# Transformer encoder step: gated linear attention, latent attention, convolutional FFN

A Trainium2 kernel in Tile, and a series of changes to it. Each change is traced through the code, then its result is given.

The kernel keeps activations feature-major, as sixteen [128, 544] tiles holding 512 prompt and 32 sample tokens, and splits each into a high and a low float32r part so that `mm3` sums three products in PSUM. After the input normalisation, latent attention runs over four head pairs, interleaved with the projections of the first recurrent heads. The eight recurrent heads then run as `levels` (seven doubling block sizes) and `finish`, with results parked in the DRAM tiles `cat_dr` or, for the last head, kept in SBUF. The output projection, a layer norm, the gated convolutional feed-forward and a last layer norm follow, with PSUM pairs drawn from `psm` and `psA`. The framework derives all semaphores from tile accesses, and a tile's slot returns to its tag when the last accessor of that tile is done.

## The inputs

The reference program's inputs, by name, type and shape:

~~~text
x_prompt: float32 [1, 512, 2048]
x_sample: float32 [1, 32, 2048]
cache_kv_latent: float32 [1, 1, 128, 256]
cache_k_rope: float32 [1, 1, 128, 64]
state_hgrn: float32 [1, 1, 8, 128, 128]
cache_ffn_conv: float32 [1, 1, 2, 5632]
lb_param: float32 [2, 1024]
ln_in_g: float32 [2048]
ln_in_b: float32 [2048]
w_in: float32 [1, 2048, 4928]
hgrn_norm_g: float32 [1, 1024]
q_a_g: float32 [1, 512]
w_q_b: float32 [1, 512, 1536]
kv_a_g: float32 [1, 256]
w_kv_b: float32 [1, 256, 2048]
w_out: float32 [1, 2048, 2048]
ln1_g: float32 [1, 2048]
ln1_b: float32 [1, 2048]
w_ffn_up: float32 [1, 2048, 5632]
w_ffn_gate: float32 [1, 2048, 5632]
conv_w: float32 [1, 3, 5632]
conv_b: float32 [1, 5632]
w_ffn_down: float32 [1, 5632, 2048]
ln2_g: float32 [1, 2048]
ln2_b: float32 [1, 2048]
~~~

## The kernel

This version passes the check below.

~~~python
from contextlib import ExitStack
import concourse.bass as bass
import concourse.tile as tile
from concourse import bass_utils, mybir
from concourse._compat import with_exitstack
F32 = mybir.dt.float32
R = mybir.dt.float32r
I32 = mybir.dt.int32
AF = mybir.ActivationFunctionType
ALU = mybir.AluOpType
AX = mybir.AxisListType
PSUM = bass.MemoryType.PSUM
P = 128
D = 2048
KD = D // P
TP = 512
TS = 32
T = TP + TS
HT = T // 2
PAST = 128
NK = TP + PAST + TS
HEADS = 8
D_IN = 4928
F_FF = 5632
NF = F_FF // P
ALPHA = 2.0 ** 0.25
LN_EPS = 1e-5
RMS_EPS = 1e-6
SCALE = 192 ** -0.5
C_LNIN_G, C_LNIN_B, C_LN1_G, C_LN1_B, C_LN2_G, C_LN2_B = (16 * i for i in range(6))
C_HG = 96
C_QAG = 104
C_KVG = 108
C_LBA = 110
C_LBB = 118
C_CW0, C_CW1, C_CW2, C_CB = (126 + NF * i for i in range(4))
C_HIST = 126 + 4 * NF
N_PAR = C_HIST + 4 * NF
TOK = [(0, 128), (128, 256), (256, 384), (384, 512), (416, 544)]
CAT_ORDER = list(range(8, 16)) + list(range(8))
LEVELS = [1, 2, 4, 8, 16, 32, 64]
@with_exitstack
def tile_encoder_step(ctx, tc, xp, xs, w_in, w_q_b, w_kv_b, w_out, w_up, w_gate, w_down,
                      par_d, latp_d, krp_d, st_d, ident_d, cos_d, sin_d, amask_d, hmask_d,
                      y_d, lat_d, kr_d, stp_d, sts_d, conv_d):
    nc = tc.nc
    V, A, G, PE = nc.vector, nc.scalar, nc.gpsimd, nc.tensor
    const = ctx.enter_context(tc.tile_pool(name="const", bufs=1))
    wp = ctx.enter_context(tc.tile_pool(name="wp", bufs=3))
    ap = ctx.enter_context(tc.tile_pool(name="ap", bufs=KD))
    dram = ctx.enter_context(tc.tile_pool(name="dram", bufs=1, space=bass.MemoryType.DRAM))
    h0_dr = [dram.tile([P, T], F32, name=f"h0d{k}", tag=f"h0d{k}") for k in range(KD)]
    cat_dr = [dram.tile([P, 2, T], F32, name=f"catd{k}", tag=f"catd{k}") for k in range(KD // 2)]
    par = const.tile([P, N_PAR], F32, name="par")
    ident = const.tile([P, P], F32, name="ident")
    ones = const.tile([P, 1], F32, name="ones")
    nhalf = const.tile([P, 5], F32, name="nhalf")
    lb = const.tile([P, 8], F32, name="lb")
    oml = const.tile([P, 8], F32, name="oml")
    def col(c):
        return par[:, c:c + 1]
    def halves(x):
        return x.rearrange("p (j c) -> p j c", j=2)
    def load_raw(src, kc, ncols):
        raw = wp.tile([P, 1024], F32, name="raw", tag="raw")
        rv = raw[:, :kc * ncols].rearrange("p (k c) -> p k c", k=kc)
        nc.sync.dma_start(rv, src)
        return rv
    def split_w(rv, kc, ncols, views=None):
        wh = wp.tile([P, 1024], R, name="wh", tag="wh")
        wl = wp.tile([P, 1024], R, name="wl", tag="wl")
        hv = wh[:, :kc * ncols].rearrange("p (k c) -> p k c", k=kc)
        lv = wl[:, :kc * ncols].rearrange("p (k c) -> p k c", k=kc)
        for src, dst in (views or [(lambda t: t, lambda t: t)]):
            A.activation(dst(hv), src(rv), AF.Copy)
            V.tensor_tensor(out=dst(lv), in0=src(rv), in1=dst(hv).bitcast(F32), op=ALU.subtract)
        return hv, lv
    def piece(src, kc, ncols):
        return split_w(load_raw(src, kc, ncols), kc, ncols)
    def mm3(ps, w, wcols, a, hs, first, last):
        wh, wl = w
        ah, al = a
        prods = ((wh, ah), (wh, al), (wl, ah))
        for i, (ww, aa) in enumerate(prods):
            for j in hs:
                PE.matmul(ps[:, j, :HT], ww[:, wcols[0]:wcols[1]], aa[:, j * HT:(j + 1) * HT],
                          start=first and i == 0, stop=last and i == 2, skip_group_check=True)
    def gemm(tiles, pieces, act, nk, kc=4, korder=None):
        ks = korder or list(range(nk))
        for kk in range(nk // kc):
            wh, wl = pieces(ks[kk * kc] // kc)
            for t, ps in enumerate(tiles):
                for k in range(kc):
                    kg = ks[kk * kc + k]
                    mm3(ps, (wh[:, kg % kc], wl[:, kg % kc]), (t * P, t * P + P), act(kg), (0, 1),
                        kk == 0 and k == 0, kk == nk // kc - 1 and k == kc - 1)
    def split_act(src, bufs=None, pool=None, th="aH", tl="aL", h_eng=None, n=T):
        pool = pool or ap
        h = pool.tile([P, n], R, name=th, tag=th, **({"bufs": bufs} if bufs else {}))
        l = pool.tile([P, n], R, name=tl, tag=tl, **({"bufs": bufs} if bufs else {}))
        if h_eng == "v":
            V.tensor_copy(h, src)
        else:
            A.activation(h, src, AF.Copy)
        V.tensor_tensor(out=l, in0=src, in1=h.bitcast(F32), op=ALU.subtract)
        return h, l
    def tok_sums(ps, src):
        for j, (a, b) in enumerate(TOK):
            PE.matmul(ps[:, j:j + 1], src[:, a:b], ones, start=True, stop=True)
    def tok_bcast(ps, r):
        for j in range(4):
            PE.matmul(ps[:, j * P:(j + 1) * P], r[:, j:j + 1].to_broadcast([P, P]), ident, start=True, stop=True)
        PE.matmul(ps[:, 512:544], r[:, 4:5].to_broadcast([P, P]), ident[:, 96:128], start=True, stop=True)
    def rsqrt_cols(dst, src, n, scale, eps, tmp):
        V.tensor_scalar(out=tmp, in0=src, scalar1=scale, scalar2=eps, op0=ALU.mult, op1=ALU.add)
        G.tensor_tensor(out=dst, in0=tmp, in1=nhalf[:, :n], op=ALU.pow)
    ph1 = ExitStack()
    psm = ctx.enter_context(tc.tile_pool(name="psm", bufs=2, space=PSUM))
    aH, aL = [], []
    with tc.tile_pool(name="p0", bufs=1) as p0, tc.tile_pool(name="ps0", bufs=2, space=PSUM) as ps0:
        xt = []
        for j in range(5):
            xt.append(p0.tile([P, D], F32, name=f"x{j}", tag=f"x{j}"))
        for j in (4, 0, 1, 2, 3):
            n = P if j < 4 else TS
            src = xp[j * P:(j + 1) * P, :] if j < 4 else xs
            for q in range(2):
                nc.sync.dma_start(xt[j][:n, q * 1024:(q + 1) * 1024], src[:, q * 1024:(q + 1) * 1024])
        G.dma_start(ident, ident_d)
        G.dma_start(par, par_d)
        V.memset(ones, 1.0)
        V.memset(nhalf, -0.5)
        for j in (4, 0, 1, 2, 3):
            n = P if j < 4 else TS
            x_t = xt[j]
            mv = p0.tile([P, 2], F32, name="mv", tag="mv", bufs=5)
            rs = p0.tile([P, 2], F32, name="rs", tag="rs", bufs=5)
            if j in (1, 4):
                junk = p0.tile([P, D], F32, name="junk", tag="junk", bufs=1)
                A.activation(junk[:n], x_t[:n], AF.Copy, accum_out=rs[:n, 0:1])
                V.tensor_scalar(out=mv[:n, 0:1], in0=rs[:n, 0:1], scalar1=1.0 / D, scalar2=None, op0=ALU.mult)
                V.tensor_scalar(out=rs[:n, 1:2], in0=rs[:n, 0:1], scalar1=-1.0 / D, scalar2=None, op0=ALU.mult)
                A.activation(junk[:n], x_t[:n], AF.Square, bias=rs[:n, 1:2], accum_out=mv[:n, 1:2])
                vs = 1.0 / D
            else:
                st = p0.tile([P, 4, 6], F32, name="st", tag="st", bufs=2)
                for q in range(4):
                    V.bn_stats(out=st[:n, q], in_=x_t[:n, q * 512:(q + 1) * 512])
                V.bn_aggr(out=mv[:n], in_=st[:n])
                vs = 1.0
            G.tensor_scalar(out=rs[:n, 0:1], in0=mv[:n, 1:2], scalar1=vs, scalar2=LN_EPS, op0=ALU.mult, op1=ALU.add)
            G.tensor_tensor(out=rs[:n, 1:2], in0=rs[:n, 0:1], in1=nhalf[:n, 0:1], op=ALU.pow)
            (G if j in (0, 4) else V).tensor_scalar(out=x_t[:n], in0=x_t[:n], scalar1=mv[:n, 0:1], scalar2=rs[:n, 1:2],
                                                    op0=ALU.subtract, op1=ALU.mult)
        for k in range(KD):
            tp = ps0.tile([P, 1024], F32, name="tp", tag="tp")
            for j in range(5):
                n = P if j < 4 else TS
                PE.transpose(tp[:, j * P:j * P + n], xt[j][:n, k * P:(k + 1) * P], ident[:n, :n])
            h0 = p0.tile([P, T], F32, name="h0", tag="h0", bufs=3)
            A.activation(h0, tp[:, :T], AF.Identity, bias=col(C_LNIN_B + k), scale=col(C_LNIN_G + k))
            h, l = split_act(h0, h_eng="v")
            aH.append(h)
            aL.append(l)
            G.dma_start(h0_dr[k], h0)
        la, lbx, le = (p0.tile([P, 8], F32, name=f"lbt{i}", tag=f"lbt{i}") for i in range(3))
        a_, b_ = par[:, C_LBA:C_LBA + 8], par[:, C_LBB:C_LBB + 8]
        V.tensor_tensor(out=lbx, in0=a_, in1=b_, op=ALU.max)
        V.tensor_tensor(out=la, in0=a_, in1=lbx, op=ALU.subtract)
        V.tensor_tensor(out=le, in0=b_, in1=lbx, op=ALU.subtract)
        A.activation(la, la, AF.Exp)
        A.activation(le, le, AF.Exp)
        V.tensor_tensor(out=lbx, in0=la, in1=le, op=ALU.add)
        V.reciprocal(lbx, lbx)
        V.tensor_tensor(out=lb, in0=la, in1=lbx, op=ALU.mult)
        V.tensor_tensor(out=oml, in0=le, in1=lbx, op=ALU.mult)
    def act(k):
        return aH[k], aL[k]
    pss = ph1.enter_context(tc.tile_pool(name="pss", bufs=1, space=PSUM))
    hp = ph1.enter_context(tc.tile_pool(name="hp", bufs=6))
    def main_tile():
        return psm.tile([P, 2, 512], F32, name="main", tag="main")
    def sw_tile():
        return pss.tile([P, 1024], F32, name="sw", tag="sw")
    def s1_tile():
        return pss.tile([P, 512], F32, name="s1", tag="s1", bufs=2)
    def hold(t):
        return t[:, :, :HT]
    w_in_k = w_in.rearrange("(k p) c -> p k c", p=P)
    def in_pieces(c0, n):
        return lambda kk: piece(w_in_k[:, kk * 4:kk * 4 + 4, c0:c0 + n], 4, n)
    def head_pieces(h, s0):
        return in_pieces(h * 512 + s0 * P, 256)
    hq, hf, hi, hgate = {}, {}, {}, {}
    def head_qf(h):
        tiles = [main_tile(), main_tile()]
        gemm(tiles, head_pieces(h, 0), act, KD)
        q = hp.tile([P, T], F32, name="hproj", tag="hproj")
        A.activation(halves(q), hold(tiles[0]), AF.Copy)
        f = hp.tile([P, T], F32, name="hproj", tag="hproj")
        A.activation(halves(f), hold(tiles[1]), AF.Sigmoid)
        V.tensor_scalar(out=f, in0=f, scalar1=oml[:, h:h + 1], scalar2=lb[:, h:h + 1], op0=ALU.mult, op1=ALU.add)
        hq[h], hf[h] = q, f
    def head_ig(h):
        tiles = [main_tile(), main_tile()]
        gemm(tiles, head_pieces(h, 2), act, KD)
        i = hp.tile([P, T], F32, name="hproj", tag="hproj")
        A.activation(halves(i), hold(tiles[0]), AF.Copy)
        g = hp.tile([P, T], F32, name="hproj", tag="hproj")
        A.activation(halves(g), hold(tiles[1]), AF.Sigmoid)
        V.tensor_tensor(out=halves(g), in0=halves(g), in1=hold(tiles[1]), op=ALU.mult)
        hi[h], hgate[h] = i, g
    with tc.tile_pool(name="mp", bufs=1) as mp:
        cos = mp.tile([P, T], F32, name="cos")
        sin = mp.tile([P, T], F32, name="sin")
        amask = mp.tile([64, 2, 64], F32, name="amask")
        krs = mp.tile([P, NK], F32, name="krs")
        G.dma_start(cos, cos_d)
        G.dma_start(sin, sin_d)
        G.dma_start(amask, amask_d)
        for b in range(2):
            G.dma_start(krs[b * 64:(b + 1) * 64, TP:TP + PAST], krp_d)
        def tt():
            return mp.tile([P, T], F32, name="t", tag="t", bufs=7)
        def rms(parts, n, g0, dsts):
            sq = tt()
            xs_ = []
            for i, ps in enumerate(parts):
                x = tt()
                A.activation(halves(x), hold(ps), AF.Copy)
                xs_.append(x)
            V.tensor_tensor(out=sq, in0=xs_[0], in1=xs_[0], op=ALU.mult)
            tmp = tt()
            for x in xs_[1:]:
                G.tensor_tensor(out=tmp, in0=x, in1=x, op=ALU.mult)
                V.tensor_tensor(out=sq, in0=sq, in1=tmp, op=ALU.add)
            return sq, xs_
        def rms_fin(sq, n):
            ps = s1_tile()
            tok_sums(ps, sq)
            r0 = mp.tile([P, 5], F32, name="r0", tag="r0", bufs=2)
            r1 = mp.tile([P, 5], F32, name="r1", tag="r1", bufs=2)
            rsqrt_cols(r1, ps[:, :5], 5, 1.0 / n, RMS_EPS, r0)
            rb = sw_tile()
            tok_bcast(rb, r1)
            return rb
        def rope(x, dst_parts):
            sw = tt()
            for b in range(2):
                o = b * 64
                G.dma_start(sw[o:o + 32, :], x[o + 32:o + 64, :])
                G.dma_start(sw[o + 32:o + 64, :], x[o:o + 32, :])
            V.tensor_tensor(out=x, in0=x, in1=cos, op=ALU.mult)
            V.tensor_tensor(out=sw, in0=sw, in1=sin, op=ALU.mult)
            for dst, a, b in dst_parts:
                V.tensor_tensor(out=dst, in0=x[:, a:b], in1=sw[:, a:b], op=ALU.add)
        cq_sq = []
        cqx = []
        tiles = [main_tile(), main_tile()]
        gemm(tiles, in_pieces(4096, 256), act, KD)
        sq, xs_ = rms(tiles, 512, 0, None)
        cqx += xs_
        tiles = [main_tile(), main_tile()]
        gemm(tiles, in_pieces(4096 + 256, 256), act, KD)
        for ps in tiles:
            x = tt()
            A.activation(halves(x), hold(ps), AF.Copy)
            cqx.append(x)
            tmp = tt()
            G.tensor_tensor(out=tmp, in0=x, in1=x, op=ALU.mult)
            V.tensor_tensor(out=sq, in0=sq, in1=tmp, op=ALU.add)
        rb = rms_fin(sq, 512)
        qaH, qaL = [], []
        for k in range(4):
            V.scalar_tensor_tensor(out=cqx[k], in0=cqx[k], scalar=col(C_QAG + k), in1=rb[:, :T],
                                   op0=ALU.mult, op1=ALU.mult)
            h, l = split_act(cqx[k], bufs=4, pool=mp, th="qaH", tl="qaL")
            qaH.append(h)
            qaL.append(l)
        tiles = [main_tile(), main_tile()]
        gemm(tiles, in_pieces(4096 + 512, 256), act, KD)
        sq, xs_ = rms(tiles, 256, 0, None)
        rb = rms_fin(sq, 256)
        latH, latL = [], []
        for k in range(2):
            lx = mp.tile([P, NK], F32, name="lx", tag="lx", bufs=2)
            G.dma_start(lx[:, TP:TP + PAST], latp_d[k * P:(k + 1) * P, :])
            V.scalar_tensor_tensor(out=lx[:, :TP], in0=xs_[k][:, :TP], scalar=col(C_KVG + k), in1=rb[:, :TP],
                                   op0=ALU.mult, op1=ALU.mult)
            V.scalar_tensor_tensor(out=lx[:, TP + PAST:], in0=xs_[k][:, TP:], scalar=col(C_KVG + k), in1=rb[:, TP:T],
                                   op0=ALU.mult, op1=ALU.mult)
            G.dma_start(lat_d[k * P:(k + 1) * P, :TP], lx[:, :TP])
            G.dma_start(lat_d[k * P:(k + 1) * P, TP:], lx[:, TP + PAST:])
            h, l = split_act(lx, bufs=2, pool=mp, th="latH", tl="latL", n=NK)
            latH.append(h)
            latL.append(l)
        kt = main_tile()
        for kk in range(2):
            rv = load_raw(w_in_k[:, kk * 8:kk * 8 + 8, 4096 + 768:4096 + 832], 8, 64)
            wh = wp.tile([P, 1024], R, name="wh", tag="wh")
            wl = wp.tile([P, 1024], R, name="wl", tag="wl")
            hv = wh.rearrange("p (k c) -> p k c", k=8)
            lv = wl.rearrange("p (k c) -> p k c", k=8)
            for b in range(2):
                s = slice(b * 64, b * 64 + 64)
                A.activation(hv[:, :, s], rv, AF.Copy)
                V.tensor_tensor(out=lv[:, :, s], in0=rv, in1=hv[:, :, s].bitcast(F32), op=ALU.subtract)
            for k in range(8):
                mm3(kt, (hv[:, k], lv[:, k]), (0, P), act(kk * 8 + k), (0, 1), kk == 0 and k == 0, kk == 1 and k == 7)
        kx = tt()
        A.activation(halves(kx), hold(kt), AF.Copy)
        rope(kx, [(krs[:, :TP], 0, TP), (krs[:, TP + PAST:], TP, T)])
        G.dma_start(kr_d[:, :TP], krs[0:64, :TP])
        G.dma_start(kr_d[:, TP:], krs[0:64, TP + PAST:])
        w_q_k = w_q_b.rearrange("(k p) c -> p k c", p=P)
        w_kv_k = w_kv_b.rearrange("(k p) c -> p k c", p=P)
        VT = [(0, 128), (128, 256), (256, 384), (384, 512), (512, 640), (544, 672)]
        def proj_pair(pr):
            ws = []
            for kk in range(2):
                rv = load_raw(w_q_k[:, kk * 2:kk * 2 + 2, pr * 384:(pr + 1) * 384], 2, 384)
                r4 = lambda t: t.rearrange("p k (h c) -> p k h c", h=2)
                ws.append(split_w(rv, 2, 384, [
                    (lambda t: r4(t)[:, :, :, 0:128], lambda t: t[:, :, 0:256].rearrange("p k (h c) -> p k h c", h=2)),
                    (lambda t: r4(t)[:, :, :, 128:192], lambda t: t[:, :, 256:384].rearrange("p k (h c) -> p k h c", h=2)),
                ]))
            qs = []
            for t in (2, 0, 1):
                ps = main_tile()
                for k in range(4):
                    wh, wl = ws[k // 2]
                    mm3(ps, (wh[:, k % 2], wl[:, k % 2]), (t * P, t * P + P), (qaH[k], qaL[k]), (0, 1), k == 0, k == 3)
                x = tt()
                A.activation(halves(x), hold(ps), AF.Copy)
                if t == 2:
                    rope(x, [(x, 0, T)])
                qs.append(x)
            qr, qn = qs[0], qs[1:]
            wkh, wkl = piece(w_kv_k[:, :, pr * 512:(pr + 1) * 512], 2, 512)
            kn = []
            for h in range(2):
                ps = main_tile()
                for k in range(2):
                    for i, (w, a) in enumerate(((wkh, latH), (wkh, latL), (wkl, latH))):
                        for j in range(2):
                            PE.matmul(ps[:, j, :336], w[:, k, h * 256:h * 256 + 128], a[k][:, j * 336:(j + 1) * 336],
                                      start=k == 0 and i == 0, stop=k == 1 and i == 2, skip_group_check=True)
                x = mp.tile([P, NK], F32, name="kn", tag="kn", bufs=2)
                A.activation(halves(x), ps[:, :, :336], AF.Copy)
                kn.append(x)
            vt = mp.tile([P, 6, 2, P], F32, name="vt", tag="vt")
            for g in range(3):
                ps = main_tile()
                for j in range(2):
                    a, b = VT[g * 2 + j]
                    for k in range(2):
                        for i, (w, l) in enumerate(((wkh, latH), (wkh, latL), (wkl, latH))):
                            PE.matmul(ps[:, j, :256], l[k][:, a:b],
                                      w[:, k, :].rearrange("p (h c) -> p h c", h=2)[:, :, 128:256],
                                      start=k == 0 and i == 0, stop=k == 1 and i == 2)
                A.activation(vt[:, 2 * g:2 * g + 2].rearrange("p j h c -> p j (h c)"), ps[:, :, :256], AF.Copy)
            return qn, qr, kn, vt
        def softmax(sc, n, nq, keys):
            mx = mp.tile([P, 2], F32, name="mx", tag="mx", bufs=2)
            rs = mp.tile([P, 2], F32, name="rsum", tag="rsum", bufs=2)
            p = mp.tile([P, 2, 512], F32, name="p", tag="p", bufs=2)
            V.reduce_max(out=mx[:nq, :n], in_=sc, axis=AX.X, negate=True)
            V.tensor_scalar(out=mx[:nq, :n], in0=mx[:nq, :n], scalar1=SCALE, scalar2=None, op0=ALU.mult)
            for j in range(n):
                A.activation(p[:nq, j, :keys], sc[:, j], AF.Exp, bias=mx[:nq, j:j + 1], scale=SCALE,
                             accum_out=rs[:nq, j:j + 1])
            V.reciprocal(rs[:nq, :n], rs[:nq, :n])
            for j in range(n):
                V.tensor_scalar(out=p[:nq, j, :keys], in0=p[:nq, j, :keys], scalar1=rs[:nq, j:j + 1], scalar2=None,
                                op0=ALU.mult)
            return p
        def attend(pr, qn, qr, kn, vt):
            o = mp.tile([P, 2, T], F32, name="o", tag="o")
            for b in range(4):
                nk = (b + 1) * P
                q0 = b * P
                sc = sw_tile().rearrange("p (j c) -> p j c", j=2)
                for j in range(2):
                    PE.matmul(sc[:, j, :nk], qn[j][:, q0:q0 + P], kn[j][:, :nk], start=True, stop=False)
                    PE.matmul(sc[:, j, :nk], qr[j * 64:(j + 1) * 64, q0:q0 + P], krs[j * 64:(j + 1) * 64, :nk],
                              start=False, stop=True)
                V.tensor_tensor(out=sc[:64, :, q0 + 64:nk], in0=sc[:64, :, q0 + 64:nk], in1=amask, op=ALU.add)
                p = softmax(sc[:, :, :nk], 2, P, nk)
                pT = []
                for j in range(2):
                    tp = s1_tile()
                    for k in range(b + 1):
                        PE.transpose(tp[:, k * P:(k + 1) * P], p[:, j, k * P:(k + 1) * P], ident)
                    t = mp.tile([P, 512], F32, name="pT", tag="pT", bufs=2)
                    A.activation(t[:, :nk], tp[:, :nk], AF.Copy)
                    pT.append(t)
                po = s1_tile()
                for j in range(2):
                    for k in range(b + 1):
                        PE.matmul(po[:, j * P:(j + 1) * P], vt[:, k, j, :], pT[j][:, k * P:(k + 1) * P],
                                  start=k == 0, stop=k == b)
                A.activation(o[:, :, q0:q0 + P], po[:, :256].rearrange("p (j c) -> p j c", j=2), AF.Copy)
            sc = sw_tile()
            for j in range(2):
                s = slice(j * 32, j * 32 + 32)
                PE.matmul(sc[s, :160], qn[j][:, TP:T], kn[j][:, TP:NK], start=True, stop=False,
                          tile_position=(0, j * 32), skip_group_check=True)
                PE.matmul(sc[s, :160], qr[j * 64:(j + 1) * 64, TP:T], krs[j * 64:(j + 1) * 64, TP:NK],
                          start=False, stop=True, tile_position=(j * 64, j * 32), skip_group_check=True)
            p = softmax(sc[:64, :160].rearrange("p (j c) -> p j c", j=1), 1, 64, 160)
            tp = s1_tile()
            PE.transpose(tp[:, 0:64], p[:64, 0, 0:128], ident[:64, :64])
            PE.transpose(tp[:, 64:128], p[:64, 0, 32:160], ident[:64, :64])
            t = mp.tile([P, 512], F32, name="pT", tag="pT", bufs=2)
            A.activation(t[:, :P], tp[:, :P], AF.Copy)
            po = s1_tile()
            for j in range(2):
                PE.matmul(po[:, j * 32:(j + 1) * 32], vt[:, 4, j, :], t[:, j * 32:(j + 1) * 32], start=True, stop=False)
                PE.matmul(po[:, j * 32:(j + 1) * 32], vt[96:128, 5, j, :], t[96:128, 64 + j * 32:96 + j * 32],
                          start=False, stop=True, tile_position=(96, 0))
            A.activation(o[:, :, TP:T], po[:, :64].rearrange("p (j c) -> p j c", j=2), AF.Copy)
            G.dma_start(cat_dr[4 + pr], o)
        head_qf(0)
        cur = proj_pair(0)
        for pr in range(4):
            attend(pr, *cur)
            if pr < 3:
                cur = proj_pair(pr + 1)
            if pr == 1:
                head_ig(0)
            elif pr == 3:
                head_qf(1)
    w_out_k = w_out.rearrange("(k p) c -> p k c", p=P)
    def out_group(tiles, g, cH, cL):
        gemm(tiles, lambda kk: piece(w_out_k[:, kk * 4:kk * 4 + 4, g * 256:(g + 1) * 256], 4, 256),
             lambda k: (cH[k], cL[k]), KD, korder=CAT_ORDER)
    with tc.tile_pool(name="gp", bufs=1) as gp:
        hm = gp.tile([P, T + 272 * 7], I32, name="hm")
        G.dma_start(hm, hmask_d)
        attnT = [gp.tile([P, T], F32, name=f"attnT{i}", tag=f"attnT{i}") for i in range(2)]
        for t in attnT:
            G.memset(t, 0.0)
        rec = {}
        def levels(h):
            q, f = hq[h], hf[h]
            at = attnT[h % 2]
            s0 = gp.tile([P, P], F32, name="s0", tag="s0", bufs=2)
            nc.sync.dma_start(s0, st_d[h])
            Kp = gp.tile([P, T], F32, name="Kp", tag="Kp", bufs=2)
            Qp = gp.tile([P, T], F32, name="Qp", tag="Qp", bufs=2)
            G.tensor_scalar(out=Kp, in0=f, scalar1=-1.0, scalar2=1.0, op0=ALU.mult, op1=ALU.add)
            V.tensor_tensor(out=Qp, in0=q, in1=f, op=ALU.mult)
            dps = sw_tile()
            for j, (a, b) in enumerate(TOK):
                t0 = a if j < 4 else TP
                PE.matmul(dps[:, t0:b], Kp[:, a:b], q[:, t0:b], start=True, stop=True)
            V.copy_predicated(out=at, mask=hm[:, :T], data=dps[:, :T])
            tot = f
            for li, m in enumerate(LEVELS):
                n = T if m <= 16 else TP
                nb = n // (2 * m)
                Qv = Qp[:, :n].rearrange("p (b w m) -> p b w m", w=2, m=m)
                Kv = Kp[:, :n].rearrange("p (b w m) -> p b w m", w=2, m=m)
                Av = at[:, :n].rearrange("p (b w m) -> p b w m", w=2, m=m)
                Tv = tot[:, :n // m].rearrange("p (b w) -> p b w", w=2)
                ps = s1_tile()
                bt = 64 // m
                for j, (a, b) in enumerate(TOK[:5 if m <= 16 else 4]):
                    if j < 4:
                        PE.matmul(ps[:, j * 64:(j + 1) * 64], Kp[:, a:b], Qv[:, j * bt:(j + 1) * bt, 1, :],
                                  start=True, stop=True)
                    else:
                        PE.matmul(ps[:, 256:272], Kp[:, a:b], Qv[:, 4 * bt:nb, 1, :], start=True, stop=True)
                V.copy_predicated(out=Av[:, :, 1, :],
                                  mask=hm[:, T + 272 * li:T + 272 * li + n // 2].rearrange("p (b m) -> p b m", m=m),
                                  data=ps[:, :n // 2].rearrange("p (b m) -> p b m", m=m))
                V.tensor_tensor(out=Qv[:, :, 1, :], in0=Qv[:, :, 1, :], in1=Tv[:, :, 0:1].to_broadcast([P, nb, m]),
                                op=ALU.mult)
                G.tensor_tensor(out=Kv[:, :, 0, :], in0=Kv[:, :, 0, :], in1=Tv[:, :, 1:2].to_broadcast([P, nb, m]),
                                op=ALU.mult)
                if m == 16 or m == 64:
                    nt = gp.tile([P, 32], F32, name="totk", tag=f"tot{m}", bufs=2)
                else:
                    nt = gp.tile([P, 272], F32, name="tot", tag="tot", bufs=2)
                G.tensor_tensor(out=nt[:, :nb], in0=Tv[:, :, 0], in1=Tv[:, :, 1], op=ALU.mult)
                if m == 16:
                    tots = nt
                tot = nt
            rec[h] = Kp, Qp, tot, tots, at, s0
        def finish(h):
            v, gate = hi[h], hgate[h]
            Kp, Qp, tot, tots, at, s0 = rec[h]
            kT = gp.tile([P, 5, P], F32, name="kT", tag="kT", bufs=1)
            vT = gp.tile([P, 5, P], F32, name="vT", tag="vT", bufs=1)
            for src, dst in ((v, vT), (Kp, kT)):
                tp = sw_tile()
                for j, (a, b) in enumerate(TOK):
                    PE.transpose(tp[:, j * P:(j + 1) * P], src[:, a:b], ident)
                A.activation(dst.rearrange("p j c -> p (j c)"), tp[:, :640], AF.Copy)
            ss = s1_tile()
            for c in range(4):
                PE.matmul(ss[:, c * P:(c + 1) * P], kT[:, c], vT[:, c], start=True, stop=True)
            S = [None]
            for c in range(4):
                sc = gp.tile([P, P], F32, name="S", tag="S", bufs=5)
                if c == 0:
                    V.tensor_copy(sc, ss[:, 0:P])
                else:
                    V.scalar_tensor_tensor(out=sc, in0=S[c], scalar=tot[:, c:c + 1], in1=ss[:, c * P:(c + 1) * P],
                                           op0=ALU.mult, op1=ALU.add)
                S.append(sc)
            G.dma_start(stp_d[h], S[4])
            ss = s1_tile()
            PE.matmul(ss[:, :P], kT[96:128, 4], vT[96:128, 4], start=True, stop=True, tile_position=(96, 0))
            s1o = gp.tile([P, P], F32, name="s1o", tag="s1o", bufs=2)
            V.scalar_tensor_tensor(out=s1o, in0=s0, scalar=tots[:, 16:17], in1=ss[:, :P], op0=ALU.mult, op1=ALU.add)
            G.dma_start(sts_d[h], s1o)
            ops_ = sw_tile()
            for c, (ta, tb) in enumerate(TOK):
                cs = slice(c * P, (c + 1) * P)
                st = S[c] if c < 4 else s0
                PE.matmul(ops_[:, cs], at[:, ta:tb], vT[:, c], start=True, stop=c == 0)
                if c:
                    PE.matmul(ops_[:, cs], Qp[:, ta:tb], st, start=False, stop=True)
            o3 = ops_[:, :640].rearrange("p (c v) -> p c v", c=5)
            sq = gp.tile([P, 5, P], F32, name="sqg", tag="sqg", bufs=1)
            A.activation(sq, o3, AF.Square)
            r0 = gp.tile([P, 5], F32, name="r0", tag="r0", bufs=2)
            r1 = gp.tile([P, 5], F32, name="r1", tag="r1", bufs=2)
            V.reduce_sum(out=r0, in_=sq, axis=AX.X)
            rsqrt_cols(r1, r0, 5, 1.0 / P, RMS_EPS, r0)
            on = gp.tile([P, 5, P], F32, name="on", tag="on", bufs=1)
            V.tensor_tensor(out=on, in0=o3, in1=r1[:, :, None].to_broadcast([P, 5, P]), op=ALU.mult)
            tp = sw_tile()
            for c in range(4):
                PE.transpose(tp[:, c * P:(c + 1) * P], on[:, c], ident)
            PE.transpose(tp[:, TP:TP + P], on[:, 4], ident)
            o = gp.tile([P, T], F32, name="og", tag="og", bufs=2)
            V.scalar_tensor_tensor(out=o[:, :TP], in0=tp[:, :TP], scalar=col(C_HG + h), in1=gate[:, :TP],
                                   op0=ALU.mult, op1=ALU.mult)
            V.scalar_tensor_tensor(out=o[:, TP:], in0=tp[:, TP + 96:TP + 128], scalar=col(C_HG + h), in1=gate[:, TP:],
                                   op0=ALU.mult, op1=ALU.mult)
            if h < HEADS - 1:
                G.dma_start(cat_dr[h // 2][:, h % 2, :], o)
            else:
                cH[h], cL[h] = split_act(o)
        cH, cL = {}, {}
        levels(0)
        levels(1)
        head_ig(1)
        finish(0)
        head_qf(2)
        finish(1)
        for h in range(2, HEADS):
            if h > 2:
                head_qf(h)
            levels(h)
            if h > 2:
                finish(h - 1)
            head_ig(h)
        finish(HEADS - 1)
        for k in CAT_ORDER[:-1]:
            cx = gp.tile([P, T], F32, name="cx", tag="cx", bufs=4)
            nc.sync.dma_start(cx, cat_dr[k // 2][:, k % 2, :])
            cH[k], cL[k] = split_act(cx)
        wo_tiles = [main_tile(), main_tile()]
        out_group(wo_tiles, 0, cH, cL)
    ph1.close()
    psA = ctx.enter_context(tc.tile_pool(name="psA", bufs=2, space=PSUM))
    zp = ctx.enter_context(tc.tile_pool(name="zp", bufs=KD))
    seq = [0]
    def acc_tile():
        seq[0] += 1
        if (seq[0] - 1) // 2 % 2:
            return main_tile()
        return psA.tile([P, 2, 512], F32, name="acc", tag="acc")
    class Norm:
        def __init__(self, pool):
            self.pool, self.s1, self.s2, self.c, self.z = pool, None, None, None, []
        def wide(self, tag, bufs=1):
            return self.pool.tile([P, T], F32, name=tag, tag=tag, bufs=bufs)
        def small(self, tag):
            return self.pool.tile([P, 5], F32, name=tag, tag=tag, bufs=1)
        def sq(self, z):
            d = self.wide("n_d", 2)
            V.tensor_tensor(out=d, in0=z, in1=self.cb, op=ALU.subtract)
            A.activation(d, d, AF.Square)
            if self.s2 is None:
                self.s2 = d
                self.s2 = self.wide("n_s2")
                V.tensor_copy(self.s2, d)
            else:
                V.tensor_tensor(out=self.s2, in0=self.s2, in1=d, op=ALU.add)
        def add(self, z):
            self.z.append(z)
            n = len(self.z)
            if n == 1:
                self.s1 = self.wide("n_s1")
                G.tensor_scalar(out=self.s1, in0=z, scalar1=1.0, scalar2=None, op0=ALU.mult)
            else:
                (V if n == KD else G).tensor_tensor(out=self.s1, in0=self.s1, in1=z, op=ALU.add)
            if n == KD // 2:
                ps = acc_tile().rearrange("p j c -> p (j c)")
                tok_sums(ps, self.s1)
                self.ct = self.small("n_ct")
                V.tensor_scalar(out=self.ct, in0=ps[:, :5], scalar1=2.0 / D, scalar2=None, op0=ALU.mult)
                ps = acc_tile().rearrange("p j c -> p (j c)")
                tok_bcast(ps, self.ct)
                self.cb = self.wide("n_cb")
                V.tensor_copy(self.cb, ps[:, :T])
                for zz in self.z:
                    self.sq(zz)
            elif n > KD // 2:
                self.sq(z)
        def stats(self):
            ps = acc_tile().rearrange("p j c -> p (j c)")
            tok_sums(ps, self.s1)
            tok_sums(ps[:, 5:10], self.s2)
            mu, dm, m2, va, rs = (self.small(f"n_{t}") for t in ("mu", "dm", "m2", "va", "rs"))
            V.tensor_scalar(out=mu, in0=ps[:, :5], scalar1=1.0 / D, scalar2=None, op0=ALU.mult)
            V.tensor_tensor(out=dm, in0=mu, in1=self.ct, op=ALU.subtract)
            V.tensor_tensor(out=m2, in0=dm, in1=dm, op=ALU.mult)
            V.scalar_tensor_tensor(out=va, in0=ps[:, 5:10], scalar=1.0 / D, in1=m2, op0=ALU.mult, op1=ALU.subtract)
            V.tensor_scalar(out=va, in0=va, scalar1=1.0, scalar2=LN_EPS, op0=ALU.mult, op1=ALU.add)
            G.tensor_tensor(out=rs, in0=va, in1=nhalf, op=ALU.pow)
            ps = acc_tile().rearrange("p j c -> p (j c)")
            tok_bcast(ps, mu)
            self.mub = self.wide("n_cb")
            A.activation(self.mub, ps[:, :T], AF.Copy)
            ps = acc_tile().rearrange("p j c -> p (j c)")
            tok_bcast(ps, rs)
            self.rsb = self.wide("n_s1")
            A.activation(self.rsb, ps[:, :T], AF.Copy)
    x1H, x1L, ys = [], [], []
    with tc.tile_pool(name="wo", bufs=1) as wo:
        nrm = Norm(wo)
        zt = []
        for g in range(8):
            if g:
                tiles = [acc_tile(), acc_tile()]
                out_group(tiles, g, cH, cL)
            else:
                tiles = wo_tiles
            for t in range(2):
                k = 2 * g + t
                z = zp.tile([P, T], F32, name="z", tag="z")
                nc.sync.dma_start(z, h0_dr[k])
                V.scalar_tensor_tensor(out=halves(z), in0=halves(z), scalar=ALPHA, in1=hold(tiles[t]),
                                       op0=ALU.mult, op1=ALU.add)
                zt.append(z)
                nrm.add(z)
        nrm.stats()
        for k in range(KD):
            z = zt[k]
            V.tensor_tensor(out=z, in0=z, in1=nrm.mub, op=ALU.subtract)
            V.tensor_tensor(out=z, in0=z, in1=nrm.rsb, op=ALU.mult)
            x1 = wo.tile([P, T], F32, name="x1", tag="x1", bufs=3)
            A.activation(x1, z, AF.Identity, bias=col(C_LN1_B + k), scale=col(C_LN1_G + k))
            h, l = split_act(x1)
            x1H.append(h)
            x1L.append(l)
            y = zp.tile([P, T], F32, name="z", tag="z")
            G.tensor_scalar(out=y, in0=x1, scalar1=ALPHA, scalar2=None, op0=ALU.mult)
            ys.append(y)
    w_up_k = w_up.rearrange("(k p) c -> p k c", p=P)
    w_gate_k = w_gate.rearrange("(k p) c -> p k c", p=P)
    w_down_k = w_down.rearrange("(k p) c -> p k c", p=P)
    def x1act(k):
        return x1H[k], x1L[k]
    with tc.tile_pool(name="ff", bufs=1) as ff:
        uc = ff.tile([P, NF, 4], F32, name="uc")
        hid = {}
        def up_pair(p):
            ups = [acc_tile(), acc_tile()]
            gemm(ups, lambda kk: piece(w_up_k[:, kk * 4:kk * 4 + 4, p * 256:(p + 1) * 256], 4, 256), x1act, KD)
            sil = []
            for t in range(2):
                fi = 2 * p + t
                ext = ff.tile([P, 548], F32, name="ext", tag="ext", bufs=2)
                G.tensor_scalar(out=ext.rearrange("p (a b) -> p a b", a=2)[:, 0:1, 0:2],
                                in0=par[:, C_HIST + 4 * fi:C_HIST + 4 * fi + 2].rearrange("p (a b) -> p a b", a=1),
                                scalar1=1.0, scalar2=None, op0=ALU.mult)
                G.tensor_scalar(out=ext[:, 514:516], in0=par[:, C_HIST + 4 * fi + 2:C_HIST + 4 * fi + 4],
                                scalar1=1.0, scalar2=None, op0=ALU.mult)
                A.activation(ext[:, 2:546].rearrange("p (j c) -> p j c", c=272)[:, :, :240], ups[t][:, :, :240], AF.Copy)
                A.activation(ext.rearrange("p (j c) -> p j c", c=274)[:, :, 242:274], ups[t][:, :, 240:272], AF.Copy)
                G.tensor_scalar(out=uc[:, fi, 0:2], in0=ext[:, 512:514], scalar1=1.0, scalar2=None, op0=ALU.mult)
                G.tensor_scalar(out=uc[:, fi, 2:4], in0=ext[:, 546:548], scalar1=1.0, scalar2=None, op0=ALU.mult)
                a = ff.tile([P, 546], F32, name="a", tag="a", bufs=2)
                A.activation(a, ext[:, 2:548], AF.Identity, bias=col(C_CB + fi), scale=col(C_CW2 + fi))
                V.scalar_tensor_tensor(out=a, in0=ext[:, 1:547], scalar=col(C_CW1 + fi), in1=a, op0=ALU.mult, op1=ALU.add)
                V.scalar_tensor_tensor(out=a, in0=ext[:, 0:546], scalar=col(C_CW0 + fi), in1=a, op0=ALU.mult, op1=ALU.add)
                s = ff.tile([P, T], F32, name="sil", tag="sil", bufs=2)
                A.activation(s[:, :TP], a[:, :TP], AF.Silu)
                A.activation(s[:, TP:], a[:, 514:546], AF.Silu)
                sil.append(s)
            gts = [acc_tile(), acc_tile()]
            gemm(gts, lambda kk: piece(w_gate_k[:, kk * 4:kk * 4 + 4, p * 256:(p + 1) * 256], 4, 256), x1act, KD)
            for t in range(2):
                V.tensor_tensor(out=halves(sil[t]), in0=halves(sil[t]), in1=hold(gts[t]), op=ALU.mult)
                hid[2 * p + t] = split_act(sil[t], bufs=7, pool=ff, th="hH", tl="hL")
        def down(g, done=None):
            for c in range(8):
                tiles = [acc_tile(), acc_tile()]
                gemm(tiles, lambda kk: piece(w_down_k[:, g * 4:g * 4 + 4, c * 256:(c + 1) * 256], 4, 256),
                     lambda k: hid[g * 4 + k], 4)
                for t in range(2):
                    y = ys[2 * c + t]
                    V.tensor_tensor(out=halves(y), in0=halves(y), in1=hold(tiles[t]), op=ALU.add)
                    if done:
                        done(y)
        for g in range(NF // 4):
            up_pair(2 * g)
            if g:
                down(g - 1)
            up_pair(2 * g + 1)
        G.dma_start(conv_d, uc)
        nrm2 = Norm(ff)
        down(NF // 4 - 1, nrm2.add)
        nrm2.stats()
        for k in range(KD):
            y = ys[k]
            V.tensor_tensor(out=y, in0=y, in1=nrm2.mub, op=ALU.subtract)
            V.tensor_tensor(out=y, in0=y, in1=nrm2.rsb, op=ALU.mult)
            A.activation(y, y, AF.Identity, bias=col(C_LN2_B + k), scale=col(C_LN2_G + k))
            nc.sync.dma_start(y_d[k * P:(k + 1) * P, :], y)
def _tables():
    import numpy as np
    inv = (10000.0 ** (-np.arange(0, 64, 2) / 64.0)).astype(np.float32)
    pos = np.concatenate([np.arange(TP), PAST + np.arange(TS)]).astype(np.float32)
    ang = (pos[:, None] * inv[None, :]).astype(np.float64)
    row = np.arange(P) % 64
    cos = np.cos(ang)[:, row % 32].T.astype(np.float32)
    sin = (np.sin(ang)[:, row % 32] * np.where(row < 32, -1.0, 1.0)[None, :]).T.astype(np.float32)
    amask = np.full((64, 2, 64), -1e30, np.float32)
    s = np.arange(P)[:, None]
    sl = s - 96
    t = np.arange(P)[None, :]
    ts_ = np.arange(TS)[None, :]
    parts = [np.concatenate([s == t] * 4 + [sl == ts_], axis=1)]
    for m in LEVELS:
        tt = t[:, (np.arange(P) // m) % 2 == 1]
        main = (s // (2 * m) == tt // (2 * m)) & ((s // m) % 2 == 0)
        sm = np.zeros((P, 16), bool)
        if m <= 16:
            tq = ts_[:, (np.arange(TS) // m) % 2 == 1]
            sm = (sl >= 0) & (sl // (2 * m) == tq // (2 * m)) & ((sl // m) % 2 == 0)
        parts.append(np.concatenate([main] * 4 + [sm], axis=1))
    hmask = np.concatenate(parts, axis=1).astype(np.int32)
    return (np.eye(P, dtype=np.float32), np.ascontiguousarray(cos), np.ascontiguousarray(sin), amask,
            np.ascontiguousarray(hmask))
_OUTS = [("y", (D, T)), ("lat", (256, T)), ("kr", (64, T)), ("stp", (HEADS, P, P)), ("sts", (HEADS, P, P)),
         ("conv", (P, NF, 4))]
def _arrays(i):
    import numpy as np
    i = {k: np.asarray(v) for k, v in i.items()}
    def cols(a):
        return a.reshape(-1, P).T
    hist = i["cache_ffn_conv"][0, 0]
    hist = np.stack([np.zeros_like(hist[0]), np.zeros_like(hist[0]), hist[0], hist[1]], axis=-1)
    hist = hist.reshape(NF, P, 4).transpose(1, 0, 2).reshape(P, NF * 4)
    par = np.concatenate([cols(i[n]) for n in ("ln_in_g", "ln_in_b", "ln1_g", "ln1_b", "ln2_g", "ln2_b", "hgrn_norm_g",
                                               "q_a_g", "kv_a_g")]
                         + [cols(i["lb_param"][0]), cols(i["lb_param"][1])]
                         + [cols(i["conv_w"][0, j]) for j in range(3)] + [cols(i["conv_b"][0]), hist], axis=1)
    ident, cos, sin, amask, hmask = _tables()
    w_in = i["w_in"][0]
    w_h = w_in[:, :4096].reshape(D, 4, HEADS, P).transpose(0, 2, 1, 3).reshape(D, 4096)
    w_in = np.concatenate([w_h, w_in[:, 4096:]], axis=1)
    arrs = [("xp", i["x_prompt"][0]), ("xs", i["x_sample"][0]), ("w_in", w_in), ("w_q_b", i["w_q_b"][0]),
            ("w_kv_b", i["w_kv_b"][0]), ("w_out", i["w_out"][0]), ("w_up", i["w_ffn_up"][0]),
            ("w_gate", i["w_ffn_gate"][0]), ("w_down", i["w_ffn_down"][0]), ("par", par),
            ("latp", i["cache_kv_latent"][0, 0].T), ("krp", i["cache_k_rope"][0, 0].T), ("st", i["state_hgrn"][0, 0]),
            ("ident", ident), ("cos", cos), ("sin", sin), ("amask", amask), ("hmask", hmask)]
    return {"in_" + n: np.ascontiguousarray(a) for n, a in arrs}
def _unpack(o):
    import numpy as np
    c = np.ascontiguousarray
    y, lat, kr, conv = o["y"].T, o["lat"].T, o["kr"].T, o["conv"]
    conv = conv.transpose(2, 1, 0).reshape(4, F_FF)
    return (c(y[None, :TP]), c(y[None, TP:]), c(lat[None, None, :TP]), c(kr[None, None, :TP]), o["stp"][None, None],
            c(conv[None, None, :2]), c(lat[None, None, TP:]), c(kr[None, None, TP:]), o["sts"][None, None],
            c(conv[None, None, 2:]))
def kernel(**inputs):
    import concourse.bacc as bacc
    from concourse.bass_utils import run_bass_kernel_spmd
    nc = bacc.Bacc("TRN2", target_bir_lowering=False, num_devices=1)
    arrays = _arrays(inputs)
    args = [nc.dram_tensor(n, a.shape, mybir.dt.from_np(a.dtype), kind="ExternalInput").ap()
            for n, a in arrays.items()]
    args += [nc.dram_tensor("out_" + n, s, F32, kind="ExternalOutput").ap() for n, s in _OUTS]
    with tile.TileContext(nc) as tc:
        tile_encoder_step(tc, *args)
    r = run_bass_kernel_spmd(nc, [arrays], core_ids=[0])
    return _unpack({n: r.results[0]["out_" + n] for n, _ in _OUTS})
~~~

## The check

Each version is built for the chip and then run in the instruction-level simulator with its race detector on. The run must end, and the outputs must be finite and agree with the reference within bounds. A version can fail by a data race (a PSUM bank conflict among them), a semaphore race, a deadlock, NaN or inf, wrong values, a read of memory that it has not written, or a refusal by the build. The simulator fills memory that was never written with NaN and refuses most reads of bytes that still belong to an earlier tile. Tile gives a tile its slot at its first write; tiles of one tag take their slots in the order in which the code first writes them, while other ready work may be reordered; a deadlock over slots is found when the kernel is built.

## Change 1, to the kernel above

~~~diff
--- before.py
+++ after.py
@@ -633,14 +633,17 @@
             A.activation(self.rsb, ps[:, :T], AF.Copy)
     x1H, x1L, ys = [], [], []
     with tc.tile_pool(name="wo", bufs=1) as wo:
+        cH, cL = {}, {}
+        for k in list(range(8, 16)) + list(range(8)):
+            cx = wo.tile([P, T], F32, name="cx", tag="cx", bufs=4)
+            nc.sync.dma_start(cx, cat_dr[k // 2][:, k % 2, :])
+            cH[k], cL[k] = split_act(cx)
         nrm = Norm(wo)
         zt = []
         for g in range(8):
-            if g:
-                tiles = [acc_tile(), acc_tile()]
-                out_group(tiles, g, cH, cL)
-            else:
-                tiles = wo_tiles
+            tiles = [acc_tile(), acc_tile()]
+            gemm(tiles, lambda kk: piece(w_out_k[:, kk * 4:kk * 4 + 4, g * 256:(g + 1) * 256], 4, 256),
+                 lambda k: (cH[k], cL[k]), KD, korder=list(range(8, 16)) + list(range(8)))
             for t in range(2):
                 k = 2 * g + t
                 z = zp.tile([P, T], F32, name="z", tag="z")
~~~

The change reloads all sixteen `cat_dr` halves in the `wo` pool, splits them again, and computes group 0 of the output projection there instead of using `wo_tiles`. Two things are to be checked: whether every half that the new loop reads from `cat_dr`, head 7's included, has been written, and whether the `aH` and `aL` slots can be given to a second set of splits in that order.

The new loop runs `k` over 8 to 15 and then 0 to 7 and loads `cat_dr[k // 2][:, k % 2, :]`, so it reads both halves of all eight DRAM tiles. Halves 8 to 15 are written by `G.dma_start(cat_dr[4 + pr], o)` for `pr` 0 to 3, two halves each. Halves 0 to 6 are written by `G.dma_start(cat_dr[h // 2][:, h % 2, :], o)`, which stands under `if h < HEADS - 1:`. Head 7 takes the `else`, `cH[h], cL[h] = split_act(o)`, and stays in SBUF. No line writes `cat_dr[3][:, 1, :]`.

`ap` has `KD` = 16 buffers for each of `aH` and `aL`, and the first set of splits fills all sixteen. Apart from the subtraction in `split_act` itself, its only readers are group 0's matmuls into `wo_tiles`, which need nothing from `wo`. As they end, slots return and the second sixteen splits can be written; no circle forms.

The loop therefore reaches its last trip, `k` = 7. There `nc.sync.dma_start(cx, ...)` reads a [128, 544] half that still holds the simulator's NaN fill.

Verdict: it produces NaN or inf.

Result: the version produced NaN or inf.

~~~text
NonfiniteError: catd3_85 has 69632 nan elements, 100%
~~~

## Change 2, to the kernel above

~~~diff
--- before.py
+++ after.py
@@ -120,38 +120,29 @@
     with tc.tile_pool(name="p0", bufs=1) as p0, tc.tile_pool(name="ps0", bufs=2, space=PSUM) as ps0:
         xt = []
         for j in range(5):
-            xt.append(p0.tile([P, D], F32, name=f"x{j}", tag=f"x{j}"))
-        for j in (4, 0, 1, 2, 3):
             n = P if j < 4 else TS
+            x_t = p0.tile([P, D], F32, name=f"x{j}", tag=f"x{j}")
             src = xp[j * P:(j + 1) * P, :] if j < 4 else xs
             for q in range(2):
-                nc.sync.dma_start(xt[j][:n, q * 1024:(q + 1) * 1024], src[:, q * 1024:(q + 1) * 1024])
+                nc.sync.dma_start(x_t[:n, q * 1024:(q + 1) * 1024], src[:, q * 1024:(q + 1) * 1024])
+            xt.append(x_t)
         G.dma_start(ident, ident_d)
         G.dma_start(par, par_d)
         V.memset(ones, 1.0)
         V.memset(nhalf, -0.5)
-        for j in (4, 0, 1, 2, 3):
+        for j in range(5):
             n = P if j < 4 else TS
             x_t = xt[j]
-            mv = p0.tile([P, 2], F32, name="mv", tag="mv", bufs=5)
-            rs = p0.tile([P, 2], F32, name="rs", tag="rs", bufs=5)
-            if j in (1, 4):
-                junk = p0.tile([P, D], F32, name="junk", tag="junk", bufs=1)
-                A.activation(junk[:n], x_t[:n], AF.Copy, accum_out=rs[:n, 0:1])
-                V.tensor_scalar(out=mv[:n, 0:1], in0=rs[:n, 0:1], scalar1=1.0 / D, scalar2=None, op0=ALU.mult)
-                V.tensor_scalar(out=rs[:n, 1:2], in0=rs[:n, 0:1], scalar1=-1.0 / D, scalar2=None, op0=ALU.mult)
-                A.activation(junk[:n], x_t[:n], AF.Square, bias=rs[:n, 1:2], accum_out=mv[:n, 1:2])
-                vs = 1.0 / D
-            else:
-                st = p0.tile([P, 4, 6], F32, name="st", tag="st", bufs=2)
-                for q in range(4):
-                    V.bn_stats(out=st[:n, q], in_=x_t[:n, q * 512:(q + 1) * 512])
-                V.bn_aggr(out=mv[:n], in_=st[:n])
-                vs = 1.0
-            G.tensor_scalar(out=rs[:n, 0:1], in0=mv[:n, 1:2], scalar1=vs, scalar2=LN_EPS, op0=ALU.mult, op1=ALU.add)
+            st = p0.tile([P, 4, 6], F32, name="st", tag="st", bufs=2)
+            mv = p0.tile([P, 2], F32, name="mv", tag="mv", bufs=2)
+            rs = p0.tile([P, 2], F32, name="rs", tag="rs", bufs=2)
+            for q in range(4):
+                V.bn_stats(out=st[:n, q], in_=x_t[:n, q * 512:(q + 1) * 512])
+            V.bn_aggr(out=mv[:n], in_=st[:n])
+            G.tensor_scalar(out=rs[:n, 0:1], in0=mv[:n, 1:2], scalar1=1.0, scalar2=LN_EPS, op0=ALU.mult, op1=ALU.add)
             G.tensor_tensor(out=rs[:n, 1:2], in0=rs[:n, 0:1], in1=nhalf[:n, 0:1], op=ALU.pow)
-            (G if j in (0, 4) else V).tensor_scalar(out=x_t[:n], in0=x_t[:n], scalar1=mv[:n, 0:1], scalar2=rs[:n, 1:2],
-                                                    op0=ALU.subtract, op1=ALU.mult)
+            V.tensor_scalar(out=x_t[:n], in0=x_t[:n], scalar1=mv[:n, 0:1], scalar2=rs[:n, 1:2],
+                            op0=ALU.subtract, op1=ALU.mult)
         for k in range(KD):
             tp = ps0.tile([P, 1024], F32, name="tp", tag="tp")
             for j in range(5):
~~~

The change loads and normalises the five input tiles in index order, takes all statistics with `bn_stats` and `bn_aggr`, normalises on the Vector engine, and cuts `mv` and `rs` to two buffers. Two things are to be checked: whether each `mv` and `rs` slot stays held until its tile's last reader is done, and whether the 32-row tile `x4` is read only in rows that were loaded.

Each `mv` tile is first written by `V.bn_aggr`, then read by the Pool `tensor_scalar` and, as `scalar1`, by the Vector `tensor_scalar` that normalises `x_t`. Each `rs` tile is written by two Pool instructions and read by that same Vector instruction. With two buffers, the third `mv` and `rs` (`j` = 2) take their slots only when the normalisation of `j` = 0 or of `j` = 1 is done. Either instruction needs its own input tile, its own `mv` and `rs`, and through them `nhalf`; nothing of `j` = 2 or later. Five tiles thus pass through two slots without a circle. `st` is free again after its `bn_aggr`.

For `j` = 4, `n` is 32, and two DMAs load rows 0 to 31, 1024 columns each. Statistics, `nhalf[:n, 0:1]` and normalisation all stop at `:n`. The transpose reads `xt[j][:n, k * P:(k + 1) * P]` against `ident[:n, :n]` and fills columns 512 to 543 of `tp`; the other four fill 0 to 511. `A.activation` reads `tp[:, :T]`, exactly those 544 columns.

Four chunks of 512 cover `D` = 2048, and `bn_aggr` yields mean and variance, so `scalar1=1.0` is the right scale.

Verdict: it passes the check.

Result: the version passed the check.

## Change 3, to the kernel above

~~~diff
--- before.py
+++ after.py
@@ -478,10 +478,7 @@
                                 op=ALU.mult)
                 G.tensor_tensor(out=Kv[:, :, 0, :], in0=Kv[:, :, 0, :], in1=Tv[:, :, 1:2].to_broadcast([P, nb, m]),
                                 op=ALU.mult)
-                if m == 16 or m == 64:
-                    nt = gp.tile([P, 32], F32, name="totk", tag=f"tot{m}", bufs=2)
-                else:
-                    nt = gp.tile([P, 272], F32, name="tot", tag="tot", bufs=2)
+                nt = gp.tile([P, 272], F32, name="tot", tag="tot", bufs=3)
                 G.tensor_tensor(out=nt[:, :nb], in0=Tv[:, :, 0], in1=Tv[:, :, 1], op=ALU.mult)
                 if m == 16:
                     tots = nt
~~~

The change puts the block-total tiles of every level in `levels` under one tag, `tot`, with three buffers, replacing the separate `tot16`, `tot64` and `tot` tags. Two things are to be checked: whether each level reads only those columns of the previous `tot` that were written, and whether the `tot` and `tots` that `rec` keeps until `finish` leave slots for the next head's `levels`.

Level `m` writes `nt[:, :nb]` with `nb = n // (2 * m)`: 272, 136, 68, 34, 17, 8 and 4 columns. The next level reads `tot[:, :n // m]`: 272, 136, 68, 34, then 16 of the 17, then 8. `finish` reads `tots[:, 16:17]` and columns 1 to 3 of the last `tot`. Every column read is written.

`levels(0)` leaves two of the three slots held: its `m` = 16 tile as `tots` and its `m` = 64 tile as `tot`. `levels(1)` comes before `finish(0)`. Its `m` = 1 tile takes the third slot. At `m` = 2 the Pool product reads that tile through `Tv` while writing a new `nt`, so a fourth slot is needed.

Only `finish(0)` can return head 0's two tiles, in instructions that also read `ss`, an `s1` tile. In code order that `s1` tile follows all seven of `levels(1)`. Head 1's `m` = 8 matmuls need `Qp` and `Kp` as scaled at `m` = 4 by the missing `m` = 2 totals, so their `s1` tile is never written. `finish(0)` waits on `levels(1)`, which waits for `finish(0)`'s slots.

Verdict: it deadlocks.

Result: the version deadlocked.

~~~text
DeadlockException: Deadlock detected!
Tile s0_4110 (needed by I-4111, InstDMACopy from kernel.py::448) is waiting for a slot of tag 's0' (without tag= or offset=, a tile's tag is its name) of pool 'gp' (bufs=2); all of that tag's slots are held by s0_3360, s0_3448.
Tile cx_7502 (needed by I-7503, InstDMACopy from kernel.py::561) is waiting for a slot of tag 'cx' (without tag= or offset=, a tile's tag is its name) of pool 'gp' (bufs=4); all of that tag's slots are held by cx_7478, cx_7484, cx_7490, cx_7496.
Tile tot_3481 (needed by I-3482, InstTensorTensor from kernel.py::482) is waiting for a slot of tag 'tot' (without tag= or offset=, a tile's tag is its name) of pool 'gp' (bufs=3); all of that tag's slots are held by tot_3426, tot_3446, tot_3470.
[cut]
~~~

## Change 4, to the kernel above

~~~diff
--- before.py
+++ after.py
@@ -571,9 +571,10 @@
     seq = [0]
     def acc_tile():
         seq[0] += 1
-        if (seq[0] - 1) // 2 % 2:
-            return main_tile()
-        return psA.tile([P, 2, 512], F32, name="acc", tag="acc")
+        return psA.tile([P, 2, 512], F32, name="acc", tag=f"acc{(seq[0] - 1) // 2 % 2}")
+    def layer_norm(pool, z, n_first, finish):
+        pass
+    w_out_k = w_out.rearrange("(k p) c -> p k c", p=P)
     class Norm:
         def __init__(self, pool):
             self.pool, self.s1, self.s2, self.c, self.z = pool, None, None, None, []
~~~

The change makes `acc_tile` draw every tile from `psA` under two alternating tags, `acc0` and `acc1`, instead of sharing with `main_tile`, and adds an empty `layer_norm` and a second `w_out_k`. Two things are to be checked: whether `psA` and the still-open `psm` together fit the eight PSUM banks, and whether the calls from `Norm` never need more live tiles of one tag than its two buffers.

A [128, 2, 512] fp32 tile takes 4 KiB per partition. The Trainium skill's PSUM page gives each partition eight banks of 2 KiB, so such a tile is two banks. `psA` has `bufs=2`, and slots are counted per tag. `tag=f"acc{(seq[0] - 1) // 2 % 2}"` yields two tags, so the pool asks for 2 × 2 × 2 = 8 banks, all of PSUM. `ph1.close()` gives back `pss`, but `psm` was entered on `ctx` and lives until the function ends. Its tag `main` holds two tiles, 4 banks. Eight banks are asked for where four remain.

Within one tag the demand would be modest. A GEMM pair needs two tiles, and `Norm.add` reaches `n == KD // 2` at the second tile of a pair, after the Vector engine has read both. `stats` draws three tiles in turn, each read out by instructions that need no later one. The empty `layer_norm` emits nothing, and `w_out_k` is the same view again.

The count of banks decides: `psA` cannot be placed beside `psm`, and no instruction gets to run.

Verdict: the build refuses it.

Result: the version was refused by the build.

~~~text
ValueError: Not enough space for pool "psA" with 16 kb per partition, max_allocated=0 in MemoryType.PSUM. There was 4 banks left
  Pool allocated at kernel.py:569
  line 794, in kernel: tile_encoder_step(tc, *args)
~~~
